# A change to a kernel

A Trainium2 kernel in raw Bass. Each change is traced through the code before it is run; then its result is given, and at the end why.

## The inputs

From the reference program:

~~~python
D_MODEL = 1024
BATCH = 1
SEQ = 1024
DEPTH = 2
DEC_BATCH = 8
DEC_SEQ = 1
PAST_LEN = 256
PAGE_SIZE = 128
N_MIXERS = 2
N_A_LAYERS = (DEPTH + 1) // 2
N_B_LAYERS = DEPTH // 2
WINDOWS = (128, 512, 2048)
DILATIONS = (1, 4, 16)
N_GROUPS = 3
A_HEADS = 8
A_HEAD_DIM = 64
A_BLOCK = 128
R_HEADS = 4
R_QK_DIM = D_MODEL // R_HEADS
R_V_DIM = 2 * R_QK_DIM
R_CHUNK = 128
FFN_HIDDEN = ((8 * D_MODEL + 3 * 256 - 1) // (3 * 256)) * 256
ROPE_THETA = 10000.0
EPS = 1e-6
kernel_name = "dilated_window_retention_hybrid_step"
_drawn_inputs = setup_inputs
def setup_inputs(seed: int = 0) -> dict:
    key = jax.random.key(seed)
    ks = jax.random.split(key, 24)
    f32 = jnp.float32
    def nrm(k, shape, scale):
        return scale * jax.random.normal(k, shape, f32)
    a_width = A_HEADS * A_HEAD_DIM
    r_in = R_HEADS * (2 * R_QK_DIM + 2 * R_V_DIM)
    return {
        "x_prompt": nrm(ks[0], (BATCH, SEQ, D_MODEL), 1.0),
        "x_sample": nrm(ks[1], (DEC_BATCH, DEC_SEQ, D_MODEL), 1.0),
        "cache_kv_g0": nrm(ks[2], (N_A_LAYERS, DEC_BATCH, min(WINDOWS[0], PAST_LEN), 2, A_HEADS, A_HEAD_DIM), 1.0),
        "cache_kv_g1": nrm(ks[3], (N_A_LAYERS, DEC_BATCH, min(WINDOWS[1], PAST_LEN), 2, A_HEADS, A_HEAD_DIM), 1.0),
        "cache_kv_g2": nrm(ks[4], (N_A_LAYERS, DEC_BATCH, min(WINDOWS[2], PAST_LEN), 2, A_HEADS, A_HEAD_DIM), 1.0),
        "state_retention": nrm(ks[5], (N_B_LAYERS, DEC_BATCH, R_HEADS, R_QK_DIM, R_V_DIM), 1.0),
        "mix_norm": 1.0 + nrm(ks[6], (DEPTH, D_MODEL), 0.1),
        "ffn_norm": 1.0 + nrm(ks[7], (DEPTH, D_MODEL), 0.1),
        "a_w_qkv": nrm(ks[8], (N_A_LAYERS, D_MODEL, N_GROUPS * 3 * a_width), D_MODEL ** -0.5),
        "a_q_norm": 1.0 + nrm(ks[9], (N_A_LAYERS, N_GROUPS, A_HEAD_DIM), 0.1),
        "a_k_norm": 1.0 + nrm(ks[10], (N_A_LAYERS, N_GROUPS, A_HEAD_DIM), 0.1),
        "a_w_o": nrm(ks[11], (N_A_LAYERS, a_width, D_MODEL), a_width ** -0.5),
        "r_w_in": nrm(ks[12], (N_B_LAYERS, D_MODEL, r_in), D_MODEL ** -0.5),
        "r_out_norm": 1.0 + nrm(ks[13], (N_B_LAYERS, R_HEADS, R_V_DIM), 0.1),
        "r_w_o": nrm(ks[14], (N_B_LAYERS, R_HEADS * R_V_DIM, D_MODEL), (R_HEADS * R_V_DIM) ** -0.5),
        "f_w_gate": nrm(ks[15], (DEPTH, D_MODEL, FFN_HIDDEN), D_MODEL ** -0.5),
        "f_w_up": nrm(ks[16], (DEPTH, D_MODEL, FFN_HIDDEN), D_MODEL ** -0.5),
        "f_w_down": nrm(ks[17], (DEPTH, FFN_HIDDEN, D_MODEL), FFN_HIDDEN ** -0.5),
    }
def setup_inputs(seed=0):
    import zlib
    import numpy as np
    out = dict(_drawn_inputs(seed))
    spreads = {}
    factors = {'a_q_norm': 2.956}
    for name, (base, spread) in spreads.items():
        noise = np.random.default_rng([zlib.crc32(name.encode()), seed]).standard_normal(out[name].shape)
        drawn = base * np.exp(spread * noise) if base else spread * noise
        out[name] = __import__('jax').numpy.asarray(drawn.astype(out[name].dtype))
    for name, factor in factors.items():
        out[name] = (out[name] * factor).astype(out[name].dtype)
    return out
~~~

## The kernel

This version passes the check below. Parts that the changes do not touch are left out, as marked.

~~~python
from contextlib import ExitStack
import concourse.bass as bass
from concourse import mybir
F32 = mybir.dt.float32
F32R = mybir.dt.float32r
ALU = mybir.AluOpType
ACT = mybir.ActivationFunctionType
AX = mybir.AxisListType
P = 128
D = 1024
KC = D // P
NS, NP = 8, 1024
T = NS + NP
# ... lines 14 to 18 left out
G, H, DH = 3, 8, 64
AW = H * DH
RH, RQ, RV = 4, 256, 512
# ... lines 22 to 27 left out
RS = 4
# ... lines 29 to 34 left out
J_FFN1 = J_RO + RH * RO_J
U_QKV = 0
U_WO = U_QKV + 6 * G
U_FFN0 = U_WO + 3
U_R1 = U_FFN0 + 3 * FG
U_RO = U_R1 + 6 * RH
U_FFN1 = U_RO + 3 * RH
UNITS = U_FFN1 + 3 * FG
AU = G * NP // P
M_ORDER = (1, 2, 0, 3, 4, 5, 6, 7, 8)
PAIRS = 3 * G
TILES = PAIRS * MT
QB, RW = 3, 3
AT_PIECES = [2 if a // 8 == 2 else 1 for a in range(AU)]
AT_PREV = [1 <= a < 8 or 8 <= a < 16 and a % 2 == 1 for a in range(AU)]
QS = 4
HEAD_ORDER = (2, 4, 3, 5, 0, 6, 1, 7)
TURN_ORDER = (1, 2, 0, 3)
# ... lines 53 to 63 stand in the diff
    return (ch + RS - 1) % RS
def tile_done(n):
    return 2 * MT * (n // MT) + 6 * (n % MT // 3) + n % 3 + 4
def tile_stores(n):
    return 4 if M_ORDER[n % MT] == 0 else 1
def stores_to(n, b):
    return sum(tile_stores(x) for x in range(b, n, QB))
def r_stores_to(n, b):
    return sum(4 if x == 6 + M_ORDER.index(0) else 1 for x in range(b, n, RW))
def r_stored(h, n):
    b = n % RW
    return h * (16 * r_stores_to(27, b)) + 16 * (r_stores_to(n, b) + 1)
def tile_columns(m):
    return 0 if m == 0 else NS + P * (m - 1)
def trunk(nc, x, w, c, kv_cache, state_in, y, kv_p, kv_s, ret_p, ret_s, scratch):
    qkv_dram, acc_dram, q_dram, k_dram, v_dram, g_dram = scratch
    ctx = ExitStack()
    def sb(name, shape, dt=F32, scope=None):
        return (scope or ctx).enter_context(nc.sbuf_tensor(name, shape, dt))
# ... lines 83 to 93 left out
    ident = sb("ident", [P, P])
# ... lines 95 to 133 left out
    sb("top_hidden", [P, 4 * T], scope=top)
    gt = sb("gt", [P, 3, TS], scope=top)
    ur = sb("ur", [P, 3, TS], scope=top)
    A = ExitStack()
    hH = sb("hH", [P, KC, T], F32R, A)
    hL = sb("hL", [P, KC, T], F32R, A)
    B = ExitStack()
    xs0 = sb("xs0", [P, KC, NS], scope=B)
    B.close()
    sq = sb("sq", [P, 4, TS], scope=A)
    acc = sb("acc", [P, T], scope=A)
    rt = sb("rt", [P, TG, TS], scope=A)
    A.close()
    A = ExitStack()
    bS = sb("bS", [P, 2, NS, H], scope=A)
    bl = sb("bl", [NS * H, 4], scope=A)
    B = ExitStack()
# ... lines 151 to 157 stand in the diff
    pt = sb("pt", [P, H, 2, P], scope=B2)
    al = sb("al", [P, 2, H, DH + 2], scope=B2)
    sb("pad_attention", [P, 460], scope=B2)
    qkv = sb("qkv", [P, QS, 3, AW], scope=B2)
    maskP = sb("maskP", [P, 2 * P], scope=B2)
    B2.close()
    B2 = ExitStack()
    cb = sb("cb", [P, CS, G, H, DH + 2], scope=B2)
    cw = sb("cw", [P, 2, G, H], scope=B2)
    cm = sb("cm", [P, 4, H], scope=B2)
    cp = sb("cp", [P, AW], scope=B2)
    bV = sb("bV", [P, NS, 2, AW], scope=B2)
    B2.close()
    B.close()
    B = ExitStack()
    bP = sb("bP", [NS * H, 2 * P], scope=B)
    bM = sb("bM", [P, NS, NS * H], scope=B)
    bT = sb("bT", [P, 2, NS, NS * H], scope=B)
    bD = sb("bD", [P, AW // 2], scope=B)
    bE = sb("bE", [P, 2, NS], scope=B)
    bA = sb("bA", [P, AW // 2], scope=B)
    B.close()
    A.close()
# ... lines 181 to 212 left out
    ps = ctx.enter_context(nc.psum_tensor("ps", [P, 8, 512], F32))
# ... lines 214 to 238 left out
    s_done, s_masked, m_ready, p_ready = sem("s_done"), sem("s_masked"), sem("m_ready"), sem("p_ready")
    p_turned, pt_ready, pt_ready2, pv_done, acc_ready = (sem(n) for n in ("p_turned", "pt_ready", "pt_ready2", "pv_done", "acc_ready"))
# ... lines 241 to 278 left out
    def tok(t):
        return slice(t * TS, (t + 1) * TS)
# ... lines 281 to 284 left out
    with nc.Block() as block:
        @block.gpsimd
        def _(pool):
# ... lines 288 to 295 left out
            def square_sums(n):
                for x in range(TG):
                    for k in range(1, KC):
# ... lines 299 to 301 left out
                        if k == 1:
                            pool.tensor_tensor(out, sq[:, (a - 1) % 4, :], sq[:, a % 4, :], ALU.add).then_inc(sq_used, 2)
                        else:
                            pool.wait_ge(sq_used, a)
                            pool.tensor_tensor(out, out, sq[:, a % 4, :], ALU.add).then_inc(sq_used, 1)
# ... lines 307 to 342 left out
            with pool.Fori(0, RH) as h:
                load(h, 0, first)
                load(h, 1, first)
                for ch in range(8):
                    pool.wait_ge(rsq_ready, h * 8 + (ch + 1))
                    pool.tensor_tensor(rsq[:, 0:2, :], rsq[:, 0:2, :], rsq[:, 2:4, :], ALU.add).then_inc(rsq_half, 1)
                    pool.wait_ge(rsq_half, h * 8 + (ch + 1))
                    pool.tensor_tensor(rsq[:, 0, :], rsq[:, 0, :], rsq[:, 1, :], ALU.add).then_inc(rsq_added, 1)
# ... lines 351 to 356 left out
        def _(sp):
# ... lines 358 to 361 left out
            for dst, src in ((small[:, :], c["small"]), (ident[:, :], c["ident"]),
                             (ropeC[:, :, :], c["ropeC"]), (ropeS[:, :, :], c["ropeS"]), (qkg[:, :, :], c["qkg"])):
                sp.dma_start(dst, src).then_inc(const_loaded, 16)
            sp.dma_start(xT[:, :, tok(2)], x[:, :, tok(2)]).then_inc(x_loaded[2], 16)
            for r, m in enumerate(M_ORDER):
                if r >= 3:
                    sp.wait_ge(row_sum, r - 2)
                for part in ([slice(32 * j, 32 * j + 32) for j in range(4)] if m == 0 else [slice(0, P)]):
                    rows = slice(0, 32) if m == 0 else slice(tile_columns(m), tile_columns(m) + P)
                    sp.dma_start(xr[part, r % 3, :], c["x_rows"][rows, :]).then_inc(xr_loaded[r % 3], 16)
            def pieces(src, a):
                g, i = a // 8, a % 8
                if g == 0:
                    return [(slice(0, P), src[i * P:(i + 1) * P, :])]
                if g == 1:
                    return [(slice(0, P), src.rearrange("(l r) n -> r l n", r=4)[i // 2, i % 2 * P:(i % 2 + 1) * P, :])]
                by_residue = src.rearrange("(l r) n -> r l n", r=16)
                return [(slice(q * 64, (q + 1) * 64), by_residue[2 * i + q, :, :]) for q in range(2)]
            def at_load(a, tensors, loaded):
                for s in tensors:
                    for part, src in pieces(qkv_dram[a // 8, s, NS:T, :], a):
                        sp.dma_start(qkv[part, unit_slot(a), s, :], src).then_inc(loaded[a % QS], 16)
            qk_tiles = 0
            for n in range(TILES):
                pp, m, b = n // MT, M_ORDER[n % MT], n % QB
                if n == TILES - MT:
# ... lines 388 to 392 left out
                    sp.dma_start(maskP[:, :], c["maskP"]).then_inc(table_loaded, 16)
# ... lines 394 to 406 left out
            sp.dma_start(maskD[:, :], c["maskD"]).then_inc(table_loaded, 16)
            def cache_rows(b, s):
                cols = slice(s * AW, (s + 1) * AW)
                return ((slice(0, P), 0, kv_cache[0][b, :, cols]),
                        (slice(0, 64), 1, kv_cache[1][b, :, cols].rearrange("(l r) n -> l r n", r=4)[:, 0, :]),
                        (slice(64, 80), 1, kv_cache[2][b, :, cols].rearrange("(l r) n -> l r n", r=16)[:, 0, :]),
                        (slice(80, 83), 1, qkv_dram[:, 1 + s, b, :]))
            def sample_load(b):
                if b >= 2:
                    sp.wait_ge(b_scored, b - 1)
                for part, tl, src in cache_rows(b, 0):
                    sp.dma_start(bK[part, b % 2, tl, :], src).then_inc(b_loaded[b % 2], 16)
                for part, tl, g in ((slice(0, P), 0, 0), (slice(0, 64), 1, 1), (slice(64, 80), 1, 2)):
# ... lines 420 to 429 left out
            for a in range(AU):
                sp.wait_ge(acc_ready, a + 1)
                for part, dst in pieces(acc_dram[a // 8], a):
                    sp.dma_start(dst, al[part, a % 2, :, :].rearrange("p h n -> p (h n)")).then_inc(acc_stored[a % 2], 16)
                if 1 <= a and a + QS - 1 < AU:
                    at_load(a + QS - 1, (2,), av_loaded)
                if a + QS < AU:
# ... lines 437 to 446 left out
            def cb_load(m):
                rows = slice(C_ORDER[m] * P, (C_ORDER[m] + 1) * P)
                sp.dma_start(cb[:, m % CS, :, :, :].rearrange("p g h n -> p g (h n)"),
                             acc_dram[:, rows, :].rearrange("g p n -> p g n")).then_inc(cb_loaded[m % CS], 16)
            def bv_load(b):
                for part, tl, src in cache_rows(b, 1):
                    sp.dma_start(bV[part, b, tl, :], src).then_inc(bv_loaded[b // 2], 16)
# ... lines 454 to 503 left out
            def chunk_load(h, ch):
                k, c_ = ch % RS, chunk_slot(ch)
                head = bass.ds(h, 1)
                cols = slice(NS + ch * P, NS + (ch + 1) * P)
# ... lines 508 to 585 left out
        def _(act):
            def cut_hi(u, jobs, i=0, per_u=0, per_j=0):
# ... lines 588 to 591 left out
                act.activation(wH[:, s, :], raw[:, s, :], ACT.Copy).then_inc(hi_ready[s], 1)
            def norm(n, x):
                t = T_ORDER[x] if n else x
                for k in range(KC):
                    if n or k == 0:
                        x_final(act, n, x, k)
                    act.activation(hH[:, k, tok(t)], xT[:, k, tok(t)], ACT.Copy, scale=gains[:, n, k:k + 1]).then_inc(h_hi, 1)
# ... lines 599 to 610 left out
            act.activation(tokn[:, 0, 0:1], ones[:, 0:1], ACT.Copy)
            act.wait_ge(x_loaded[0], 32)
            for k in range(KC):
# ... lines 614 to 619 left out
                if k < 4:
                    hi = act.activation(wH[:, 0, k * AW:(k + 1) * AW], raw[:, 0, k * AW:(k + 1) * AW], ACT.Copy)
                if k == 3:
                    hi.then_inc(hi_ready[0], 1)
                act.activation(hH[:, k, tok(0)], xT[:, k, tok(0)], ACT.Copy, scale=gains[:, 0, k:k + 1]).then_inc(h_hi, 1)
# ... lines 625 to 631 left out
            for n in range(TILES):
# ... lines 633 to 655 left out
                        act.activation(rq[:, k, 0:heads], ss[:, k, 0:heads], ACT.Sqrt, bias=tokn[:, 0, m:m + 1], scale=1.0 / DH).then_inc(root_q, 1)
                    qk_tiles += 1
                else:
                    if n == 2 * MT:
                        act.wait_ge(tok_ready, 1)
                    act.wait_ge(stored[n % QB], 16 * (stores_to(n, n % QB) + 1))
                    act.activation(ot[:, n % QB, 0:heads * DH], ps[:, b, 0:heads * DH], ACT.Copy, scale=tokn[:, 2, m:m + 1]).then_inc(drained[b], 1)
                if n == MT - 1:
                    act.activation(tokn[:, 3, :], tokn[:, 0, :], ACT.Sqrt, scale=1.0 / EPS).then_inc(tok_root, 1)
            for b in range(QB):
                act.wait_ge(stored[b], 16 * (stores_to(TILES, b) + 1))
            for b in range(NB):
                act.sem_inc(drained[b], G * QKV_J // NB - len(range(b, TILES, NB)))
            def queries(f):
                act.wait_ge(q_turned, f + 1)
                if f:
                    act.wait_ge(s_done, 2 * f)
# ... lines 673 to 679 stand in the diff
                q = TURN_ORDER[n]
                act.wait_ge(p_turned, 4 * a + n + 1)
                src = ps[:, 7, :].rearrange("p (x h t) -> p x h t", x=2, h=2)
# ... lines 683 to 689 stand in the diff
                exps(a, EXP_ORDER[4 * half:4 * half + 4])
            queries(0)
            queries(1)
            exps_half(0, 0)
            exps_half(0, 1)
            for a in range(AU):
                turned_odd(a, 1)
                turned_odd(a, 3)
                if a + 2 < AU:
                    queries(a + 2)
                if a + 1 < AU:
                    exps_half(a + 1, 0)
                    exps_half(a + 1, 1)
            act.wait_ge(b_step, 2)
            act.activation(bP[:, 0:211], bP[:, 0:211], ACT.Exp, bias=bl[:, 0:1], accum_out=bl[:, 1:2]).then_inc(b_exp, 1)
            cut_hi(U_WO + 2, J_WO)
            def tile_exp(m):
# ... lines 707 to 709 left out
            for m in range(NP // P):
                act.wait_ge(c_step, 4 * m + 4)
                for hh in range(H):
                    part = cb[:, m % CS, 2, hh, 0:DH]
                    mult = act.activation(part, part, ACT.Copy, scale=cw[:, m % 2, 2, hh:hh + 1])
# ... lines 715 to 717 left out
                if m:
                    act.wait_ge(co_turned, m)
                    cols = slice(NS + C_ORDER[m - 1] * P, NS + (C_ORDER[m - 1] + 1) * P)
                    act.activation(oH[:, :, cols], ps[:, 6, :].rearrange("p (c t) -> p c t", c=4), ACT.Copy).then_inc(o_hi, 1)
            act.wait_ge(co_turned, NP // P)
            cols = slice(NS + C_ORDER[-1] * P, NS + (C_ORDER[-1] + 1) * P)
            act.activation(oH[:, :, cols], ps[:, 6, :].rearrange("p (c t) -> p c t", c=4), ACT.Copy).then_inc(o_hi, 1)
            act.wait_ge(b_out, 1)
            act.activation(oH[:, :, 0:NS], ps[:, 7, 0:4 * NS].rearrange("p (c t) -> p c t", c=4), ACT.Copy).then_inc(o_hi, 1)
# ... lines 727 to 753 left out
            def r1_head(h, first):
# ... lines 755 to 767 left out
                for v, m in enumerate(M_ORDER):
# ... lines 769 to 772 left out
                    width = P if m == 0 else RV
                    act.wait_ge(job_done, h * R1_J + (J_R1 + 12 + tile_done(v)))
                    act.wait_ge(rstored[n % RW], r_stored(h, n))
                    act.activation(rw[:, n % RW, 0:width], ps[:, v % NB, 0:width], ACT.Copy, scale=tokn[:, 2, m:m + 1])\
                        .then_inc(v_ready, 1)
                    n += 1
                for u in range(2):
                    unit_cut(4 + u)
                    for q in range(6):
# ... lines 782 to 787 left out
                        act.activation(rw[:, n % RW, 0:TS], rw[:, n % RW, 0:TS], ACT.Copy,
# ... lines 789 to 792 left out
            def ro_head(h, last):
                act.wait_ge(head_loaded, h * 48 + 48)
                def y_cut(ch):
                    act.wait_ge(y_ready, h * 8 + (ch + 1))
                    act.activation(yH[:, :, NS + ch * P:NS + (ch + 1) * P], ry[:, ch % 2, :, :], ACT.Copy).then_inc(y_hi, 1)
                def z_scale(b):
                    act.wait_ge(z_loaded[b % RS], h * (32 * NS // RS) + 32 * (b // RS + 1))
                    act.activation(zS[:, b % RS, :, :], zS[:, b % RS, :, :], ACT.Copy, scale=g1).then_inc(z_scaled, 1)
# ... lines 801 to 803 left out
                for ch in range(8):
                    k = ch % 2
                    act.wait_ge(k_up, h * 8 + (ch + 1))
                    act.activation(kd[:, k, :, :], ps[:, 0, 0:2 * P].rearrange("p (f d) -> p f d", f=2), ACT.Copy,
# ... lines 808 to 818 left out
                    act.activation(state[:, :, :], ps[:, 2:4, :], ACT.Copy, scale=grow[ch]).then_inc(st_ready, 2)
# ... lines 820 to 832 left out
                act.activation(zo[:, :], ps[:, 7, 0:P], ACT.Copy, scale=zl[:, 2:3]).then_inc(zo_ready, 1)
                act.wait_ge(zy_step, h + 1)
                act.activation(yH[:, :, 0:NS], zy[:, :, :], ACT.Copy).then_inc(zy_hi, 1)
# ... lines 836 to 851 left out
        def _(pe):
# ... lines 853 to 857 left out
            def token_sums():
                for m in range(MT):
                    c0 = tile_columns(m)
                    for p0, p1 in [(0, P)] if m else [(32 * j, 32 * j + 32) for j in range(4)]:
                        mm = pe.matmul(ps[p0:p1, 6, 2 * m:2 * m + 2], acc[:, c0:c0 + p1 - p0], ones[:, 0:2], start=True, stop=True)
                mm.then_inc(ms_done, 1)
# ... lines 864 to 866 left out
            def passes(out, lhs, rhs, base=None):
                n = len(lhs)
                for k in range(n):
                    if base is not None:
                        pe.wait_ge(h_lo, base + k + 1)
                    for q, (a, b) in enumerate(((0, 0), (0, 1), (1, 0))):
                        mm = pe.matmul(out, lhs[k][a], rhs[k][b], start=(k == 0 and q == 0), stop=(k == n - 1 and q == 2))
                return mm
# ... lines 875 to 877 left out
            def tile_part(s, part, m, b, xs, base=None):
                c0 = tile_columns(m)
                if m == 0:
                    for kc in range(part * 4, part * 4 + 4):
                        for j in range(4):
                            mm = pe.matmul(ps[32 * j:32 * j + NS, b, 0:P], xs[:, kc, :], raw[:, s, kc % 4 * AW + j * P:kc % 4 * AW + (j + 1) * P],
                                           start=(kc == 0), stop=(kc == KC - 1))
                    return mm
                for kc in range(part * 4, part * 4 + 4):
# ... lines 887 to 890 left out
                    for q, (x_, w_) in enumerate(((hH, wH), (hH, wL), (hL, wH))):
                        mm = pe.matmul(ps[:, b, :], x_[:, kc, c0:c0 + P], w_[:, s, kc % 4 * AW:(kc % 4 + 1) * AW],
                                       start=(kc == 0 and q == 0), stop=(kc == KC - 1 and q == 2))
                return mm
# ... lines 895 to 930 left out
            def turn(f):
                k = f % QS
                pe.wait_ge(aqk_loaded[k], 32 * sum(AT_PIECES[k:f + 1:QS]))
                if f:
                    pe.wait_ge(ak_ready, f)
                for p in range(4):
                    mm = pe.transpose(ps[:, 1, p * P:(p + 1) * P], qkv[:, unit_slot(f), 1, p * P:(p + 1) * P], ident[:, :])
                mm.then_inc(k_turned, 1)
                if f:
                    pe.wait_ge(aq_ready, f)
                for p in range(4):
                    mm = pe.transpose(ps[:, 0, p * P:(p + 1) * P], qkv[:, unit_slot(f), 0, p * P:(p + 1) * P], ident[:, :])
                mm.then_inc(q_turned, 1)
            def scores(f):
                pe.wait_ge(aq_ready, f + 1)
                pe.wait_ge(ak_ready, f + 1)
                if f:
                    pe.wait_ge(s_masked, 4 * f)
                for n, x in enumerate(HEAD_ORDER):
# ... lines 950 to 958 stand in the diff
                q = TURN_ORDER[n]
                pe.wait_ge(p_ready, 8 * a + 2 * n + 2)
# ... lines 961 to 969 stand in the diff
                halves = (0, 1) if AT_PREV[a] else (1,)
                pe.wait_ge(av_loaded[k], 16 * sum(AT_PIECES[k:a + 1:QS]))
                if a + 1 < AU:
                    pe.wait_ge(s_masked, 4 * (a + 1) + 3)
                for n, q in enumerate(TURN_ORDER):
# ... lines 975 to 980 stand in the diff
                                           start=(hf == halves[0]), stop=(hf == 1))
                mm.then_inc(pv_done, 1)
            for b in range(NB):
                pe.wait_ge(drained[b], drain(J_WO - NB + b))
            turn(0)
            scores(0)
            turn(1)
            for a in range(AU):
                if a + 1 < AU:
                    scores(a + 1)
                for n in range(4):
                    turn_p(a, n)
                if a + 2 < AU:
                    turn(a + 2)
                values(a)
            pe.wait_ge(b_scored, NS)
            pe.wait_ge(acc_ready, AU)
            pe.transpose(ps[0:64, 3, 0:P], bS[:, 0, :, :].rearrange("p b h -> p (b h)"), ident[:, :])
            pe.transpose(ps[0:64, 3, P:P + 83], bS[0:83, 1, :, :].rearrange("p b h -> p (b h)"), ident[0:83, 0:83]).then_inc(b_turned, 1)
            pe.wait_ge(b_step, 4)
            pe.transpose(ps[:, 4, 0:64], bP[:, 0:P], ident[0:64, 0:64])
            pe.transpose(ps[0:83, 4, 64:128], bP[:, P:P + 83], ident[0:64, 0:64]).then_inc(b_pturned, 1)
            def combined(m):
# ... lines 1004 to 1006 left out
                for p in range(4):
                    mm = pe.transpose(ps[:, 6, p * P:(p + 1) * P], cp[:, p * P:(p + 1) * P], ident[:, :])
                mm.then_inc(co_turned, 1)
# ... lines 1010 to 1012 left out
                for rows, tl in ((slice(0, P), 0), (slice(0, 83), 1)):
                    for half in range(2):
                        mm = pe.matmul(ps[64 * half:64 * half + 64, 7, 0:AW // 2], bT[rows, tl, m, :], bV[rows, m, tl, half * (AW // 2):(half + 1) * (AW // 2)],
                                       start=(m == 0 and tl == 0), stop=(m == NS - 1 and tl == 1))
                if m == NS - 1:
                    mm.then_inc(b_pv, 1)
            def mixed(n):
# ... lines 1020 to 1025 left out
                if n == 14:
                    pe.wait_ge(b_diag, 1)
                    for p in range(4):
                        mm = pe.matmul(ps[:, 7, p * NS:(p + 1) * NS], bA[:, p % 2 * P:(p % 2 + 1) * P], bE[:, p // 2, :], start=True, stop=True)
                    mm.then_inc(b_out, 1)
# ... lines 1031 to 1099 left out
            def ro_head(h, last):
                for q in range(NB):
                    pe.wait_ge(drained[q], free(J_RO + q, h, RO_J))
                def keys(ch):
                    k = ch % RS
                    pe.wait_ge(r_loaded[k], h * (64 * 8 // RS) + 64 * (ch // RS + 1))
                    pe.wait_ge(kd_ready, h * 8 + (ch + 1))
                    c_ = chunk_slot(ch)
                    for f in range(2):
                        mm = pe.transpose(ps[:, 0, f * P:(f + 1) * P], rkT[:, c_, f, :], ident[:, :])
                    mm.then_inc(k_up, 1)
                    pe.wait_ge(sT_ready, h * 8 + (ch + 1))
                    for f in range(2):
                        mm = pe.matmul(ps[:, 1, 0:P], rkT[:, c_, f, :], rqT[:, c_, f, :], start=(f == 0), stop=(f == 1))
                    mm.then_inc(rs_done, 1)
# ... lines 1115 to 1119 left out
                def samples(b):
# ... lines 1121 to 1124 left out
                    for f in range(2):
                        for j in range(4):
                            mm = pe.matmul(ps[32 * j:32 * j + 32, 7, 0:P], zm[:, f, b, :], zS[:, b % RS, f, j * P:(j + 1) * P],
                                           start=(b == 0 and f == 0), stop=(b == NS - 1 and f == 1))
                    mm.then_inc(z_read, 1)
                keys(0)
                for ch in range(8):
# ... lines 1132 to 1143 left out
                    for f in range(2):
                        mm = pe.matmul(ps[:, 2 + f, :], kd[:, k, f, :], rv[:, chunk_slot(ch), :], start=(ch == 0), stop=True, skip_group_check=True)
                    mm.then_inc(up_done, 1)
                    pe.wait_ge(sT_ready, h * 8 + (ch + 2))
                    for e in range(4):
                        mm = pe.matmul(ps[:, 4 + k, e * P:(e + 1) * P], rv[:, chunk_slot(ch), e * P:(e + 1) * P], sT[:, k, :],
                                       start=(ch == 0), stop=True, skip_group_check=True)
                    mm.then_inc(ro_done, 1)
                    if ch < 7:
                        keys(ch + 1)
# ... lines 1154 to 1156 left out
                def before(n):
# ... lines 1158 to 1168 left out
                    if n == 5:
# ... lines 1170 to 1172 left out
                        pe.transpose(ps[:, 6, 0:P], zo[:, :], ident[:, :]).then_inc(zo_turned, 1)
# ... lines 1174 to 1183 left out
        def _(dve):
            tt, ts, stt = dve.tensor_tensor, dve.tensor_scalar, dve.scalar_tensor_tensor
            def cut_lo(u, i=0, per_u=0):
                s = u % SLOTS
                dve.wait_ge(hi_ready[s], hi_ready_at(u, i, per_u))
                tt(wL[:, s, :], raw[:, s, :], wH[:, s, :], ALU.subtract).then_inc(lo_ready[s], 1)
# ... lines 1190 to 1211 left out
            def samples_scaled(part):
                k4 = slice(part * 4, part * 4 + 4)
                tt(xs0[:, k4, :], xT[:, k4, 0:NS], gains[:, 0, k4].rearrange("p (k a) -> p k a", a=1).broadcast_to([P, 4, NS]), ALU.mult)
            def block_low(u, k):
                cols = slice(k * AW, (k + 1) * AW)
                return tt(wL[:, u, cols], raw[:, u, cols], wH[:, u, cols], ALU.subtract)
# ... lines 1218 to 1243 left out
            for n in range(TILES):
# ... lines 1245 to 1249 left out
                if n < MT:
                    dve.wait_ge(row_sum, n + 1)
                    for row, times in ((0, 1.0), (1, 64.0)):
                        ts(tokn[:, row, m:m + 1], tokn[:, 3, m:m + 1], times * EPS / D, times * EPS * EPS, ALU.mult, ALU.add)\
# ... lines 1254 to 1257 left out
                if pp % 3 == 2:
                    continue
# ... lines 1260 to 1263 left out
                for h in range(heads):
                    stt(out=qn[:, h, :], in0=ps[:, b, h * DH:(h + 1) * DH], scalar=ri[:, k, h:h + 1],
                        in1=qkg[:, pp // 3 * 2 + pp % 3, :], op0=ALU.mult, op1=ALU.mult)\
                        .then_inc(drained[b] if h == heads - 1 else rope_step, 1)
                steps += heads
                dve.wait_ge(rope_step, steps)
                dve.wait_ge(drained[b], n // NB + 2)
                tt(qc[:, 0:heads, :], qn[:, 0:heads, :], ropeC[:, m:m + 1, :].broadcast_to([P, heads, DH]), ALU.mult).then_inc(rope_step, 1)
                for a in range(2):
                    tt(qs[:, 0:heads, a * 32:(a + 1) * 32], qn[:, 0:heads, (1 - a) * 32:(2 - a) * 32],
                       ropeS[:, m:m + 1, a * 32:(a + 1) * 32].broadcast_to([P, heads, 32]), ALU.mult).then_inc(rope_step, 1)
                steps += 3
                dve.wait_ge(rope_step, steps)
                dve.wait_ge(stored[n % QB], 16 * (stores_to(n, n % QB) + 1))
                tt(ot[:, n % QB, 0:heads * DH].rearrange("p (h d) -> p h d", h=heads), qc[:, 0:heads, :], qs[:, 0:heads, :], ALU.add)\
                    .then_inc(rope_done, 1)
                qk_tiles += 1
            def keys(f):
# ... lines 1282 to 1303 stand in the diff
                dve.wait_ge(p_turned, 4 * a + n + 1)
                src = ps[:, 6, :].rearrange("p (x h t) -> p x h t", x=2, h=2)
# ... lines 1306 to 1312 stand in the diff
                    dve.tensor_reduce(bS[0:n, tl, b, :], bK[0:n, b % 2, tl, :].rearrange("p (h d) -> p h d", h=H), AX.X, ALU.add)\
                        .then_inc(done, 1)
            dve.wait_ge(table_loaded, 16)
            keys(0)
            for half in range(2):
                masked(0, half)
                maxima(0, half)
            keys(1)
            for a in range(AU):
                if a + 1 < AU:
                    masked(a + 1, 0)
# ... lines 1324 to 1335 stand in the diff
                    sample_scores(a - 1)
            def low_o(m):
                dve.wait_ge(o_hi, m + 1)
                cols = slice(NS + C_ORDER[m] * P, NS + (C_ORDER[m] + 1) * P)
                tt(oL[:, :, cols], ps[:, 6, :].rearrange("p (c t) -> p c t", c=4), oH[:, :, cols], ALU.subtract).then_inc(o_lo, 1)
            def weights(m):
                c_, k = m % CS, m % 2
                dve.wait_ge(cb_loaded[c_], 16 * (m // CS + 1))
                tt(cm[:, 0, :], cb[:, c_, 0, :, DH], cb[:, c_, 1, :, DH], ALU.min).then_inc(c_max, 1)
                dve.wait_ge(c_max, 3 * m + 1)
                tt(cm[:, 1, :], cm[:, 0, :], cb[:, c_, 2, :, DH], ALU.min).then_inc(c_max, 1)
                dve.wait_ge(c_max, 3 * m + 2)
                tt(cw[:, k, :, :], cm[:, 1:2, :].broadcast_to([P, G, H]), cb[:, c_, :, :, DH], ALU.subtract).then_inc(c_max, 1)
            def normed_weights(m):
                c_, k, n = m % CS, m % 2, 4 * m
                dve.wait_ge(cw_exp, 2 * m + 1)
                tt(cb[:, c_, :, :, DH], cw[:, k, :, :], cb[:, c_, :, :, DH + 1], ALU.mult).then_inc(c_step, 1)
                dve.wait_ge(c_step, n + 1)
                dve.tensor_reduce(cm[:, 2, :], cb[:, c_, :, :, DH].rearrange("p g h -> p h g"), AX.X, ALU.add).then_inc(c_step, 1)
# ... lines 1355 to 1357 left out
                tt(cw[:, k, :, :], cw[:, k, :, :], cm[:, 3:4, :].broadcast_to([P, G, H]), ALU.mult).then_inc(c_step, 1)
# ... lines 1359 to 1362 left out
            dve.tensor_reduce(bl[:, 0:1], bP[:, 0:211], AX.X, ALU.max, negate=True).then_inc(b_step, 1)
# ... lines 1364 to 1369 left out
            for tl, n in ((0, P), (1, 83)):
                tt(bT[0:n, tl, :, :], ps[0:n, 4, tl * 64:(tl + 1) * 64].rearrange("p (a c) -> p a c", a=1).broadcast_to([n, NS, 64]),
                   bM[0:n, :, :], ALU.mult).then_inc(b_masked, 1)
            def combine(m):
# ... lines 1374 to 1377 left out
                for g in range(2):
                    tt(cb[:, c_, g, :, 0:DH], cb[:, c_, g, :, 0:DH],
                       cw[:, k, g, :].rearrange("p (h a) -> p h a", a=1).broadcast_to([P, H, DH]), ALU.mult)\
# ... lines 1381 to 1384 left out
                tt(cb[:, c_, 0, :, 0:DH], cb[:, c_, 0, :, 0:DH], cb[:, c_, 1, :, 0:DH], ALU.add).then_inc(cm_done, 1)
# ... lines 1386 to 1389 left out
                tt(cp[:, :].rearrange("p (hp par d) -> p par hp d", hp=4, par=2),
                   cb[:, c_, 0, :, 0:DH].rearrange("p (par hp) d -> p par hp d", par=2),
                   cb[:, c_, 2, :, 0:DH].rearrange("p (par hp) d -> p par hp d", par=2), ALU.add).then_inc(co_ready, 1)
            def out_drain(j0, n, i=0, per_j=0):
# ... lines 1394 to 1396 left out
                tt(xT[:, d, tok(t)], ps[:, j % NB, 0:TS], xT[:, d, tok(t)], ALU.add).then_inc(drained[j % NB], 1)
# ... lines 1398 to 1419 left out
            tt(bA[:, :], ps[:, 7, 0:AW // 2], bD[:, :], ALU.mult).then_inc(b_diag, 1)
# ... lines 1421 to 1423 left out
            tt(oL[:, :, 0:NS], ps[:, 7, 0:4 * NS].rearrange("p (c t) -> p c t", c=4), oH[:, :, 0:NS], ALU.subtract).then_inc(o_lo, 1)
# ... lines 1425 to 1427 left out
            def ffn_turn(i, j0, u0, n=None, n_next=None, last=False):
                cut_lo(u0 + 2, i, 3)
                h0 = 6 * FG * (j0 == J_FFN1)
                def hidden(p):
# ... lines 1432 to 1435 left out
                    tt(ur[:, p % 3, :], ur[:, p % 3, :], gt[:, p % 3, :], ALU.mult).then_inc(us_ready, 1)
# ... lines 1437 to 1439 left out
                    tt(hidL[:, f, tok(t)], ur[:, p % 3, :], hidH[:, f, tok(t)], ALU.subtract).then_inc(hid_ready, 1)
                for p in range(6):
# ... lines 1442 to 1451 left out
                    tt(gt[:, p % 3, :], ps[:, jg % NB, 0:TS], rt[:, t, :], ALU.mult).then_inc(drained[jg % NB], 1)
                    dve.wait_ge(job_done, i * FFN_J + (ju + 1))
                    tt(ur[:, p % 3, :], ps[:, ju % NB, 0:TS], rt[:, t, :], ALU.mult).then_inc(drained[ju % NB], 1)
# ... lines 1455 to 1458 left out
                for x, t in enumerate(T_ORDER):
                    for d in range(KC):
# ... lines 1461 to 1463 left out
                        tt(xT[:, d, tok(t)], ps[:, j % NB, 0:TS], xT[:, d, tok(t)], ALU.add).then_inc(drained[j % NB], 1)
# ... lines 1465 to 1471 left out
            def r1_head(h, first):
                n = 0
                for u, scale in ((0, 1.0), (1, RQ ** -0.5)):
                    cut_lo(U_R1 + u + 2, h, 6)
                    for x, t in enumerate(T_ORDER):
                        if first and u == 0 and x == 1:
                            tt(xs2[:, :, :], xT[:, :, 0:NS], gains[:, 2, :].rearrange("p (k a) -> p k a", a=1).broadcast_to([P, KC, NS]),
# ... lines 1479 to 1481 left out
                        if first and u == 0:
                            recip(2, x)
                            dve.wait_ge(table_loaded, 16 * 8)
                            tt(cosR[:, tok(t)], cosR[:, tok(t)], rt[:, t, :], ALU.mult).then_inc(turned_scaled, 1)
                            tt(sinR[:, tok(t)], sinR[:, tok(t)], rt[:, t, :], ALU.mult).then_inc(turned_scaled, 1)
# ... lines 1487 to 1499 left out
                        tt(rw[:, n % RW, 0:TS], un[:, 0, :], un[:, 1, :], ALU.subtract).then_inc(rrope_step, 1)
# ... lines 1501 to 1503 left out
                        tt(rw[:, n % RW, TS:2 * TS], un[:, 2, :], un[:, 3, :], ALU.add).then_inc(rrope_done, 1)
# ... lines 1505 to 1510 left out
                for u in range(2, 6):
                    cut_lo(U_R1 + u + 2, h, 6)
                    if u < 4:
                        continue
                    for q in range(6):
# ... lines 1516 to 1519 left out
                        tt(rw[:, n % RW, 0:TS], ps[:, jj % NB, 0:TS], rt[:, T_ORDER[q // 2], :], ALU.mult).then_inc(drained[jj % NB], 1)
# ... lines 1521 to 1523 left out
            def ro_head(h, last):
                dve.wait_ge(head_loaded, h * 48 + 48)
                def y_rest(ch):
# ... lines 1527 to 1531 left out
                    tt(ry[:, k, :, :], ps[:, 4 + k, :].rearrange("p (e t) -> p e t", e=4),
                       rr[:, k, :].rearrange("p (a t) -> p a t", a=1).broadcast_to([P, 4, P]), ALU.mult).then_inc(rstep, 1)
                    dve.wait_ge(rstep, n + 2)
                    tt(ry[:, k, :, :], ry[:, k, :, :], rg[:, chunk_slot(ch), :, :], ALU.mult).then_inc(y_ready, 1)
                def y_low(ch):
                    dve.wait_ge(y_hi, h * 8 + (ch + 1))
                    cols = slice(NS + ch * P, NS + (ch + 1) * P)
                    tt(yL[:, :, cols], ry[:, ch % 2, :, :], yH[:, :, cols], ALU.subtract).then_inc(y_lo, 1)
                def turn(ch):
                    dve.wait_ge(r_loaded[ch % RS], h * (64 * 8 // RS) + 64 * (ch // RS + 1))
                    tt(qd[:, ch % 2, :, :], rqT[:, chunk_slot(ch), :, :], qdec[:, :].rearrange("p (a t) -> p a t", a=1).broadcast_to([P, 2, P]), ALU.mult).then_inc(qd_ready, 1)
                def z_add(b):
                    dve.wait_ge(z_scaled, h * NS + (b + 1))
                    for f in range(2):
                        stt(out=zS[:, b % RS, f, :], in0=zV[:, b % RS, :], scalar=zq[:, 1, f, b:b + 1], in1=zS[:, b % RS, f, :],
                            op0=ALU.mult, op1=ALU.add).then_inc(z_new, 1)
                turn(0)
                for ch in range(8):
                    k = ch % 2
                    dve.wait_ge(rs_done, h * 8 + (ch + 1))
                    tt(sT[:, k, :], ps[:, 1, 0:P], dmask[:, :], ALU.mult).then_inc(sT_ready, 1)
                    if ch < 2:
                        turn(ch + 1)
                    if ch == 0:
                        dve.wait_ge(zqg_loaded, h * 48 + 48)
                        dve.wait_ge(table_loaded, 16 * 10)
                        for f in range(2):
                            for r in range(4):
                                mm = tt(zm[:, f, :, r * NS:(r + 1) * NS], zq[:, 0, f, :].rearrange("p (a b) -> p b a", a=1).broadcast_to([P, NS, NS]),
                                        eye[:, :, r, :], ALU.mult)
                            mm.then_inc(zm_ready, 1)
# ... lines 1563 to 1584 left out
                tt(zy[:, :, :], ps[:, 6, 0:P].rearrange("p (e r) -> p e r", e=4)[:, :, 0:NS], zg[:, :, :], ALU.mult).then_inc(zy_step, 1)
                dve.wait_ge(zy_hi, h + 1)
                tt(yL[:, :, 0:NS], zy[:, :, :], yH[:, :, 0:NS], ALU.subtract).then_inc(zy_lo, 1)
# ... lines 1588 to 1638 left out
    assert n == UNITS
    return out
def tables():
    import numpy as np
    f = np.float32
    def angles(pos, half):
        inv = (10000.0 ** (-np.arange(half, dtype=f) / f(half)).astype(np.float64)).astype(f)
        ang = (pos.astype(f)[:, None] * inv[None, :]).astype(f).astype(np.float64)
        return np.cos(ang).astype(f), np.sin(ang).astype(f)
    pos = np.concatenate([np.full(NS, 256), np.arange(NP)])
    out = {}
    cos, sin = angles(pos, DH // 2)
    cols = np.stack([np.arange(P) % 32] + [tile_columns(m) + np.arange(P) for m in range(1, MT)], 1)
    out["ropeC"] = np.concatenate([cos[cols], cos[cols]], -1)
    out["ropeS"] = np.concatenate([-sin[cols], sin[cols]], -1)
    cos, sin = angles(pos, RQ // 2)
    out["cosR"], out["sinR"] = cos.T, sin.T
# ... lines 1656 to 1662 stand in the diff
    chunks = np.arange(NP // P)
    decay = np.zeros((RH, P, 1 + 2 * len(chunks)))
    decay[:, :, 0] = np.exp(lg)[:, None]
    decay[:, :, 1:9] = np.exp((P - 1.0 - i)[None, :, None] * lg[:, None, None] - P * (chunks + 1.0) * lg[:, None, None])
    decay[:, :, 9:] = np.exp(P * (chunks + 1.0) * lg[:, None])[:, None]
    out["decay"] = decay
    rel = (i[None, None, :] - i[None, :, None]).astype(np.float64)
    out["dmask"] = np.where(rel >= 0, np.exp(np.maximum(rel, 0) * lg[:, None, None]), 0.0)
    out["qdec"] = np.broadcast_to(np.exp((i + 1.0)[None, :] * lg[:, None])[:, None], (RH, P, P))
    out["eye"] = np.broadcast_to(np.stack([np.eye(NS)] + 3 * [np.zeros((NS, NS))], 1)[None], (P, NS, 4, NS))
    out["gsel"] = i[:, None] % 32 == i[None, :] % 32
    b, h = np.arange(NS * H) // H, np.arange(NS * H) % H
    out["blockmask"] = np.broadcast_to((b[None, :] == np.arange(NS)[:, None])[None], (P, NS, NS * H))
    diagonal = h[:, None] == np.arange(AW)[None, :] // DH
    out["diagmask"] = np.concatenate([diagonal[:, :AW // 2], diagonal[:, AW // 2:]], 0)
    select = b[:, None] == np.arange(NS)[None, :]
    out["select"] = np.stack([np.concatenate([select, 0 * select], 0), np.concatenate([0 * select, select], 0)], 1)
    return {k: np.ascontiguousarray(v, dtype=f) for k, v in out.items()}
def kernel(x_prompt, x_sample, cache_kv_g0, cache_kv_g1, cache_kv_g2, state_retention,
# ... lines 1682 to 1705 left out
    c["qkg"] = given("qkg", np.broadcast_to(qk[None], (P, 2 * G, DH)))
# ... lines 1707 to 1720 left out
    rows = r["y"].transpose(1, 0, 2).reshape(D, T).T
    out = [rows[NS:][None], rows[:NS][:, None]]
# ... lines 1723 to 1728 left out
~~~

## The check

Each version is built for the chip and then run in the instruction-level simulator with its race detector on. The run must end, and the outputs must be finite and agree with the reference within bounds. A version can fail by a data race, a semaphore race, a deadlock, NaN or inf, wrong values, a read of memory that it has not written, or a refusal by the build. The simulator fills memory that was never written with NaN and refuses most reads of bytes that still belong to an earlier tile.

## Change 1, to the kernel above

~~~diff
--- before.py
+++ after.py
@@ -53,11 +53,18 @@
 EXP_ORDER = (2, 3, 4, 5, 0, 1, 6, 7)
 T_ORDER = (1, 2, 0)
 C_ORDER = (2, 3, 4, 5, 6, 7, 0, 1)
+OWN = (slice(0, DH), slice(DH, P))
 OUT_TILES = [(0, 1, 2), (3, 4, 5), (6, 7)]
 def free(j, i=0, per=0):
     return i * (per // NB) + (j // NB + 1)
 def drain(j, i=0, per=0):
     return i * (per // NB) + (j // NB + 2)
+def residues(a):
+    return a >= 16
+def key_columns(a):
+    if residues(a):
+        return slice(P, P + DH)
+    return slice(0 if AT_PREV[a] else P, 2 * P)
 def unit_slot(a):
     return QS - 1 - a % QS
 def chunk_slot(ch):
@@ -151,7 +158,7 @@
     bK = sb("bK", [P, 2, 2, AW], scope=B)
     bQ = sb("bQ", [P, 2, 2, AW], scope=B)
     B2 = ExitStack()
-    maskD = sb("maskD", [P, P], scope=B2)
+    maskD = sb("maskD", [P, DH], scope=B2)
     aq = sb("aq", [P, 4, P], scope=B2)
     ak = sb("ak", [P, 2, 4, P], scope=B2)
     sc = sb("sc", [P, 2, H, 2 * P], scope=B2)
@@ -673,7 +680,7 @@
                 act.activation(aq[:, :, :], ps[:, 0, :].rearrange("p (c t) -> p c t", c=4), ACT.Copy).then_inc(aq_ready, 1)
             def exps(f, xs):
                 for x in xs:
-                    w_ = sc[:, f % 2, x, (0 if AT_PREV[f] else P):2 * P]
+                    w_ = sc[:, f % 2, x, key_columns(f)]
                     act.activation(w_, w_, ACT.Exp, bias=al[:, f % 2, x, DH:DH + 1],
                                    accum_out=al[:, f % 2, x, DH + 1:DH + 2]).then_inc(p_ready, 1)
             def turned_odd(a, n):
@@ -683,7 +690,8 @@
                 if AT_PREV[a]:
                     act.activation(pt[:, 2 * q:2 * q + 2, :, :], src, ACT.Copy).then_inc(pt_ready2, 1)
                 else:
-                    act.activation(pt[:, 2 * q:2 * q + 2, 1, :], src[:, :, 1, :], ACT.Copy).then_inc(pt_ready2, 1)
+                    w = DH if residues(a) else P
+                    act.activation(pt[:, 2 * q:2 * q + 2, 1, 0:w], src[:, :, 1, 0:w], ACT.Copy).then_inc(pt_ready2, 1)
             act.wait_ge(table_loaded, 16)
             def exps_half(a, half):
                 act.wait_ge(m_ready, 2 * a + half + 1)
@@ -950,9 +958,14 @@
                     rows = slice(x // 4 * DH, (x // 4 + 1) * DH)
                     if n == 4 and f >= 2:
                         pe.wait_ge(acc_ready, f - 1)
-                    for hf in ((0, 1) if AT_PREV[f] else (1,)):
-                        mm = pe.matmul(ps[:, 2 + x // 2, (x % 2) * 256 + hf * P:(x % 2) * 256 + (hf + 1) * P],
-                                       aq[rows, x % 4, :], ak[rows, (f + 1 + hf) % 2, x % 4, :], start=True, stop=True)
+                    if residues(f):
+                        for own in OWN:
+                            mm = pe.matmul(ps[own, 2 + x // 2, (x % 2) * 256 + P:(x % 2) * 256 + P + DH],
+                                           aq[rows, x % 4, own], ak[rows, f % 2, x % 4, own], start=True, stop=True)
+                    else:
+                        for hf in ((0, 1) if AT_PREV[f] else (1,)):
+                            mm = pe.matmul(ps[:, 2 + x // 2, (x % 2) * 256 + hf * P:(x % 2) * 256 + (hf + 1) * P],
+                                           aq[rows, x % 4, :], ak[rows, (f + 1 + hf) % 2, x % 4, :], start=True, stop=True)
                     if n in (3, 7):
                         mm.then_inc(s_done, 1)
             def turn_p(a, n):
@@ -961,9 +974,14 @@
                 if a or n >= 2:
                     pe.wait_ge((pt_ready, pt_ready2)[n % 2], 2 * a + n // 2)
                 for x in (2 * q, 2 * q + 1):
-                    for hf in ((0, 1) if AT_PREV[a] else (1,)):
-                        mm = pe.transpose(ps[:, 6 + n % 2, (x % 2) * 256 + hf * P:(x % 2) * 256 + (hf + 1) * P],
-                                          sc[:, a % 2, x, hf * P:(hf + 1) * P], ident[:, :])
+                    if residues(a):
+                        for own in OWN:
+                            mm = pe.matmul(ps[own, 6 + n % 2, (x % 2) * 256 + P:(x % 2) * 256 + P + DH],
+                                           sc[own, a % 2, x, P:P + DH], ident[own, own], start=True, stop=True)
+                    else:
+                        for hf in ((0, 1) if AT_PREV[a] else (1,)):
+                            mm = pe.transpose(ps[:, 6 + n % 2, (x % 2) * 256 + hf * P:(x % 2) * 256 + (hf + 1) * P],
+                                              sc[:, a % 2, x, hf * P:(hf + 1) * P], ident[:, :])
                 mm.then_inc(p_turned, 1)
             def values(a):
                 k = a % QS
@@ -975,6 +993,11 @@
                     pe.wait_ge((pt_ready, pt_ready2)[n % 2], 2 * a + n // 2 + 1)
                     for x in (2 * q, 2 * q + 1):
                         hd = 2 * (x % 4) + x // 4
+                        if residues(a):
+                            for own in OWN:
+                                mm = pe.matmul(ps[own, 2, x * DH:(x + 1) * DH], pt[own, x, 1, 0:DH],
+                                               qkv[own, unit_slot(a), 2, hd * DH:(hd + 1) * DH], start=True, stop=True)
+                            continue
                         for hf in halves:
                             mm = pe.matmul(ps[:, 2, x * DH:(x + 1) * DH], pt[:, x, hf, :],
                                            qkv[:, unit_slot(a - 1 + hf), 2, hd * DH:(hd + 1) * DH],
@@ -1282,22 +1305,23 @@
                 dve.wait_ge(k_turned, f + 1)
                 dve.tensor_copy(ak[:, f % 2, :, :], ps[:, 1, :].rearrange("p (c t) -> p c t", c=4)).then_inc(ak_ready, 1)
             def masked(f, half):
-                w0 = 0 if AT_PREV[f] else P
-                mask = maskD[:, :] if f >= 16 else maskP[:, w0:2 * P]
+                keys_in = key_columns(f)
+                width = keys_in.stop - keys_in.start
+                mask = maskD[:, :] if residues(f) else maskP[:, keys_in]
                 if f == 16 and half == 0:
                     dve.wait_ge(table_loaded, 32)
                 dve.wait_ge(s_done, 2 * f + half + 1)
                 for q in TURN_ORDER[2 * half:2 * half + 2]:
-                    tt(sc[:, f % 2, 2 * q:2 * q + 2, w0:2 * P], ps[:, 2 + q, :].rearrange("p (x w) -> p x w", x=2)[:, :, w0:2 * P],
-                       mask.rearrange("p (x w) -> p x w", x=1).broadcast_to([P, 2, 2 * P - w0]), ALU.add).then_inc(s_masked, 1)
+                    tt(sc[:, f % 2, 2 * q:2 * q + 2, keys_in], ps[:, 2 + q, :].rearrange("p (x w) -> p x w", x=2)[:, :, keys_in],
+                       mask.rearrange("p (x w) -> p x w", x=1).broadcast_to([P, 2, width]), ALU.add).then_inc(s_masked, 1)
             def maxima(f, half):
-                k, w0 = f % 2, 0 if AT_PREV[f] else P
+                k = f % 2
                 if half == 0:
                     dve.wait_ge(acc_stored[k], 16 + 16 * sum(AT_PIECES[k:f:2]))
                 dve.wait_ge(s_masked, 4 * f + 2 * half + 2)
                 for q in TURN_ORDER[2 * half:2 * half + 2]:
                     x = slice(2 * q, 2 * q + 2)
-                    mx = dve.tensor_reduce(al[:, k, x, DH:DH + 1], sc[:, k, x, w0:2 * P], AX.X, ALU.max, negate=True)
+                    mx = dve.tensor_reduce(al[:, k, x, DH:DH + 1], sc[:, k, x, key_columns(f)], AX.X, ALU.max, negate=True)
                 mx.then_inc(m_ready, 1)
             def turned_even(a, n):
                 q = TURN_ORDER[n]
@@ -1306,7 +1330,8 @@
                 if AT_PREV[a]:
                     dve.tensor_copy(pt[:, 2 * q:2 * q + 2, :, :], src).then_inc(pt_ready, 1)
                 else:
-                    dve.tensor_copy(pt[:, 2 * q:2 * q + 2, 1, :], src[:, :, 1, :]).then_inc(pt_ready, 1)
+                    w = DH if residues(a) else P
+                    dve.tensor_copy(pt[:, 2 * q:2 * q + 2, 1, 0:w], src[:, :, 1, 0:w]).then_inc(pt_ready, 1)
             def sample_scores(b):
                 for tl, n, done in ((0, P, b_red), (1, 83, b_scored)):
                     dve.wait_ge(b_prod, 2 * b + tl + 1)
@@ -1324,12 +1349,19 @@
                 turned_even(a, 0)
                 if a + 1 < AU:
                     masked(a + 1, 1)
-                turned_even(a, 2)
-                if a + 2 < AU:
-                    keys(a + 2)
-                if a + 1 < AU:
+                if a + 1 < AU and residues(a + 1):
                     maxima(a + 1, 0)
+                    turned_even(a, 2)
                     maxima(a + 1, 1)
+                    if a + 2 < AU:
+                        keys(a + 2)
+                else:
+                    turned_even(a, 2)
+                    if a + 2 < AU:
+                        keys(a + 2)
+                    if a + 1 < AU:
+                        maxima(a + 1, 0)
+                        maxima(a + 1, 1)
                 dve.wait_ge(pv_done, a + 1)
                 dve.tensor_copy(al[:, a % 2, :, 0:DH], ps[:, 2, :].rearrange("p (x d) -> p x d", x=H)).then_inc(acc_ready, 1)
                 if 1 <= a <= NS:
@@ -1656,7 +1688,7 @@
     i = np.arange(P)
     ok_self = i[None, :] <= i[:, None]
     out["maskP"] = np.where(np.concatenate([i[None, :] >= i[:, None], ok_self], 1), 0.0, -1e38)
-    out["maskD"] = np.where(ok_self & (i[None, :] // 64 == i[:, None] // 64), 0.0, -1e38)
+    out["maskD"] = np.where(i[None, 0:64] <= i[:, None] % 64, 0.0, -1e38)
     out["ident"] = np.eye(P)
     lg = np.log1p(-np.exp2(-5.0 - np.arange(RH))).astype(f).astype(np.float64)
     out["small"] = np.broadcast_to([EPS, 64 * EPS], (P, 2))
~~~

### Trace

1. Hunks in order.
 - Constants: `OWN`, `residues`, `key_columns` are new module names.
 - `maskD` shrinks from 128 to 64 columns, so every buffer after it in B2 moves down.
 - ACT: `exps` uses `key_columns`; `turned_odd` copies width 64 for a>=16.
 - PE `scores`: two 64-partition matmuls per head, banks 2 to 5.
 - PE `turn_p`: matmul against `ident[own, own]`, banks 6 and 7.
 - PE `values`: two 64-partition matmuls per head, bank 2.
 - DVE: `masked`, `maxima`, `turned_even` narrow; the a-loop order changes when `residues(a + 1)`.
 - Table `maskD` becomes [128, 64].

2. Addresses. The shift is 64 floats. Do moved buffers now meet bytes still live from the earlier A scope? In floats from the base of A: hH is 8*1032 = 8256, hL ends at 16512, sq (4*344) ends at 17888, acc at 18920, rt at 19952. Attention: bS 128 and bl 4, then bK 2048 and bQ 2048, so B2 begins at 4228 by sizes alone. New offsets inside B2, again by sizes alone: maskD 0, aq 64, ak 576, sc 1600, pt 5696, al 7744, pad 8800, qkv 9260, maskP 15404 to 15660. Absolute, by the same sums: qkv 13488; slot 2 was 16624 and is now 16560; slot 3 was 18160 and is now 18096; maskP was 19696 to 19952 and is now 19632 to 19888.

3. Units 0 and 1 use slots 3 and 2 (`QS - 1 - a % QS`), the ones loaded earliest. By these sums slot 2 at 16560 remains above the end of hL at 16512, by 48 floats. Slot 3 meets acc and rt, exactly as before. maskP meets rt before and after. Slots 1 and 0 met hL before too. The set of old buffers under the early slots is thus unchanged.

4. What follows in the same space: cb, cw, cm, cp, bV. CS and the waits before `bv_load` are left out. The slots free from the top down (unit 20 slot 3, up to unit 23 slot 0), and maskP's last read is unit 15. No new overlap can be shown.

5. Scores, f=16, n=0, x=2: out `ps[0:64, 3, 128:192]`, stationary `aq[0:64, 2, 0:64]`, moving `ak[0:64, 0, 2, 0:64]`; then `ps[64:128, 3, 128:192]` with columns 64:128. Rows are queries of one residue and columns are keys of the same residue. The old `hf=1` slot was `(f + 2) % 2 = f % 2`, the same ak half. K is 64 starting at 0 or 64, and output begins at 0 or 64: legal tile positions.
 Can two row tiles write one bank together? x//4 = 0 gives banks 2 and 3, x//4 = 1 gives banks 4 and 5. They never share.

6. `masked`, f=16: reads ps columns 128:192 of each 256 half, all 128 partitions; both `own` matmuls wrote them. The `s_done` increment sits on the own=64:128 matmul of n=3 and 7, and the Trainium skill's TensorE page says matmuls complete in program order, so it covers the rest. The mask view is [128, 1, 64] broadcast to [128, 2, 64], width 192-128 = 64. Table: `i[None, 0:64] <= i[:, None] % 64` gives (128, 64); row 70 permits keys 0..6, which is residue-local causality. The `table_loaded` 32 wait still precedes it.

7. `turn_p`, a=16, n=0, q=1, x=2: stationary `sc[0:64, 0, 2, 128:192]` (queries by keys), moving `ident[0:64, 0:64]`, out `ps[0:64, 6, 128:192]`, keys by queries. Second: partitions 64:128 with `ident[64:128, 64:128]`, also an identity block. All operands are F32 and the probabilities are finite, so zero products add nothing.
 Here row tile 0 and row tile 64 do write one bank close together. Is that a PSUM conflict? Their outputs are quadrants 0-1 and 2-3. The quoted vendor guide warns of different row tiles on one bank; the skill's PSUM page gives the measured collision as being per bank and 32-partition quadrant, with different quadrants clean. Disjoint quadrants here, and no shared bytes. The residual doubt is how strictly a checker treats the bank.
 `start=True` clears bits only for the quadrants written, and every group has one matmul, so nothing accumulated is lost.

8. Copies: `src` is "p (x h t)", h=1, t 0:64, that is columns 128:192 and 384:448, exactly those written. Destination `pt[:, 2q:2q+2, 1, 0:64]`. The stale part 64:128 is not read: `values` takes `pt[own, x, 1, 0:DH]`.

9. `values`, a=16: `pt[0:64, x, 1, 0:64]` is keys by queries, `qkv[0:64, slot 3, 2, ...]` is V of the first residue's keys; output is its queries. The second half likewise. Each of eight heads writes 64 columns on both halves, so the DVE read of all of bank 2 finds 512 written columns. The bank-2 guard: `s_masked` >= 4*(a+1)+3 is the third mask step, q=0, bank 2. The next score write there is n=4, guarded by `acc_ready` f-1. Both remain. As in step 7, halves lie in separate quadrants.

10. DVE reorder, first trip a=15 (a+1=16): masked(16,0), turned_even(15,0), masked(16,1), maxima(16,0), turned_even(15,2), maxima(16,1), keys(17). Could moving `maxima(16, 0)` ahead deadlock? It waits `acc_stored[0]` for unit 14, whose `acc_ready` 15 was raised in the previous trip; the store is SP work not depending on turned_even(15,2). Its `s_masked` 66 comes from masked(16,0). PE meanwhile has passed scores(16), issued before turn_p(15, .), and waits `pt_ready` 31 for n=2, already given by turned_even(15,0). Then turned_even waits `p_turned` 63, and keys(17) waits `k_turned` 18, which PE reaches after turn_p(15,3) and before values(15). No cycle.

11. Middle a=19 follows the same shape. a=21: keys(23) is the last. At a=22 keys is skipped and maxima(23, .) runs. At a=23 `a + 1 < AU` is false, so the else branch does turned_even(23,2) only. Counts remain two m_ready, four s_masked, two pt_ready per unit.

12. Hazards opened by the order: ACT may start exps(16, first half) on heads 2..5 while DVE reduces heads 0,1,6,7; disjoint. keys(a+2) overwrites `ak[a % 2]`, last used by scores(a), and scores(a+1) for a residue unit reads only `ak[(a + 1) % 2]`. masked(a+1) overwrites sc last read by turn_p(a-1), covered by the `pv_done` wait. pt writes follow values(a-1), which precedes turn_p(a) on PE.

13. Weighing: nothing fails. How c["maskD"] is handed over is in left-out lines; the table and tile shapes agree. The riskiest access is the pair of diagonal row tiles writing bank 6, 7 or 2, closed by `ps[own, ...]` landing in disjoint quadrants; next is slot 2 sitting just above hL. The forecast is a pass.

Verdict before the run: it passes the check (chance of passing: 87 in 100).

### Result

The version failed with a data race.

~~~text
RaceCondition: Single-core race (core 0)
READ(xs0) without proper synchronization with prior op WRITE(qkv) that updates aqk_loaded1 to 16, but this READ only waited on aqk_loaded1 >= 0. The prior op is SDMA packets on HWDGE queue of SP (qSPDynamicHW) engines 0,1,2,3,4,5,6,7,8,9,10,11,12,13,14,15 (#121 on engine 0).
Prior Instruction I-757 :  SP DMACopy out=[dt.float32@qkv_set+3072:[[6144, 128], [1, 512]]] in=[dt.float32@qkv_rows_set+69632:[[512, 128], [1, 512]]] queue=qSPDynamicHW mode=Copy oob_is_err=True cce_op=AluOpType.bypass single_packet=False ant_dge_precooked=True  update:S[aqk_loaded1]+=16
Current Instruction I-6425 :  PE Matmult out=[dt.float32@ps_set+1024:[[4096, 8], [1, 128]]] in=[dt.float32@raw_set+5632:[[6144, 128], [1, 128]], dt.float32@xs0_set+56:[[64, 128], [1, 8]]] start_tensor_calc=False stop_tensor_calc=True tile_size=(128, 32) tile_position=(0, 0) 
~~~

## Trying a fix

The message sets the SP load of unit 1 into `qkv_set+3072` (3072 = 2*1536, slot 2, signalled on `aqk_loaded1`) against the PE read of `xs0_set+56`, the kc=7 operand of the sample tile. `xs0` is allocated after `hL` and `B` is closed before `sq`, so `xs0` holds floats 16512 to 16576, under the start of `sq`. Slot 2 used to begin at 16632. `maskD` at `DH` columns pulls it to 16568, over the last 8 floats of `xs0`; kc=7 is 16568 to 16576. The early load needs no wait for sample matmuls at the old address and has none that orders it. The trigger is the narrower `maskD` allocation. A repair must restore 64 floats below `qkv`. A spare tensor beside `maskD` does so for every later buffer; growing `pad_attention` would restore only `qkv` and `maskP`.

~~~diff
--- before.py
+++ after.py
@@ -160,4 +160,5 @@
     B2 = ExitStack()
     maskD = sb("maskD", [P, DH], scope=B2)
+    sb("pad_mask", [P, DH], scope=B2)
     aq = sb("aq", [P, 4, P], scope=B2)
     ak = sb("ak", [P, 2, 4, P], scope=B2)
~~~

`maskD` and the spare tensor take 64 + 64 floats, the old 128, so `aq` through `maskP` return to their former addresses and slot 2 begins at 16632, 56 floats above the end of `xs0`. The space total equals the passing kernel's, and no count changes. The remaining risk is a second fault that the first hid, which would lie in the diagonal matmuls, their row tiles sharing a bank, or the reordered maxima. The trace's recount of these found none, so a pass is likely. Chance of passing: 88 in 100.

The patched version passed the check.

The run confirms that `pad_mask` removes the overlap and that the check finds no second fault behind it; the patched version was not run on a chip. The text before the run says that a repair must restore 64 floats below `qkv`, which is too strict. For this overlap 8 floats would do, since they lift slot 2 to 16576, the end of `xs0`, and so would making the load wait for the last sample matmul. Restoring all 64 is the choice that returns every later buffer to its former address. The waits before the early loads stand in left-out lines, so it is the message that shows that none of them orders this load after the read. The patch cures the fault: every buffer from `aq` to `maskP` stands where it did before the change, and no wait is added. It gives up only the 64 floats per partition that the narrower `maskD` had freed. The new DVE order is kept, but no run tested it alone.

## Why change 1 failed

The deciding rule is that two agents may not touch the same bytes without an order between them where at least one of them writes. It is in the message, and the Trainium skill's architecture page calls unsynchronised access to shared memory a real hazard. Before the change only the gap between the addresses protected these lines. A chip could be harmed too: the DMA can replace gain-scaled sample inputs of kc 7 before TensorE reads them (not run).

The trace in hindsight. Step 3 went wrong. It says that slot 2 "remains above the end of hL at 16512, by 48 floats" and concludes that "The set of old buffers under the early slots is thus unchanged." The list in step 2 names hH, hL, sq, acc and rt and leaves out `xs0 = sb("xs0", [P, KC, NS], scope=B)`, which is printed between `hL` and `sq`. Since `B.close()` follows it, it shares its start with `sq`. `tile_part` takes `xs[:, kc, :]` as the operand of its m = 0 matmuls, so this small buffer can still be read when the attention loads begin. The absolute offsets that step 2 computed were 8 floats too low but already enough. Step 13 repeats the omission by measuring slot 2 only against `hL`, and its "nothing fails" falls with it. The recounted semaphore values in steps 9 and 10 hold, and the diagonal matmuls that step 13 ranked riskiest are unchanged in the patched version, which passed.

To carry over. When a buffer in a hand-stacked scope changes size, recompute every later address and compare it with every buffer that held those bytes before, including small ones in a nested scope closed at once, and check the order against the last reads and writes of each.
